# A change to a kernel

A Trainium2 kernel in raw Bass. Each change is traced through the code before it is run; then its result is given, and at the end why.

## The inputs

From the reference program:

~~~python
D_MODEL = 1024
BATCH = 1
SEQ = 256
DEPTH = 1
EPS = 1e-6
CONV_WIDTH = 4
MIX_WIDTH = 2 * D_MODEL
ATT_HEAD_DIM = 64
ATT_WIDTH = MIX_WIDTH // 4
ATT_HEADS = ATT_WIDTH // ATT_HEAD_DIM
Q_BLOCK = 128
SSD_HEAD_DIM = 64
SSD_WIDTH = MIX_WIDTH // 2
SSD_HEADS = SSD_WIDTH // SSD_HEAD_DIM
SSD_GROUPS = 2
SSD_STATE = 128
SSD_CHUNK = 128
SSD_CONV_DIM = SSD_WIDTH + 2 * SSD_GROUPS * SSD_STATE
DT_MIN = 0.001
DT_MAX = 0.1
LRU_WIDTH = MIX_WIDTH // 4
LRU_BLOCKS = 8
LRU_BLOCK_DIM = LRU_WIDTH // LRU_BLOCKS
LRU_C = 8.0
IN_SIZES = (ATT_WIDTH, ATT_WIDTH, ATT_WIDTH, ATT_WIDTH, ATT_HEADS,
            SSD_WIDTH, SSD_CONV_DIM, SSD_HEADS,
            LRU_WIDTH, LRU_WIDTH)
D_IN = sum(IN_SIZES)
DEPTH_2 = 2
MIX_WIDTH_2 = D_MODEL // 2
RET_HEAD_DIM = 128
RET_HEADS = MIX_WIDTH_2 // RET_HEAD_DIM
RET_CHUNK = 128
ROPE_BASE = 10000.0
RWKV_HEAD_DIM = 64
RWKV_HEADS = MIX_WIDTH_2 // RWKV_HEAD_DIM
DECAY_LORA = 64
AAA_LORA = 64
GATE_LORA = 128
CONV_WIDTH_2 = 3
N_GROUPS = 4
def setup_inputs(seed=0):
    out = dict(first_inputs(seed))
    for name, value in second_inputs(seed + 1).items():
        if name != "x":
            out[name + "_2"] = value
    return out
def setup_inputs(seed=0):
    import zlib
    import numpy as np
    out = dict(_drawn_inputs(seed))
    spreads = {}
    factors = {'q_norm_g': 7.177,
     'k_norm_g': 8.0,
     'ssd_conv_b': 2.712,
     'lru_b_a': 8.0,
     'lru_b_x': 8.0,
     'norm1_g_2': 4.027,
     'norm2_g_2': 4.43,
     'final_norm_g_2': 25.321,
     'b_ada_2': 3.425,
     'b_gate_2': 8.0,
     'ret_gn_g_2': 31.384,
     'rwkv_w_lora_2': 2.986,
     'rwkv_k_k_2': 200.0,
     'rwkv_k_a_2': 5.444,
     'rwkv_gn_g_2': 200.0,
     'b_router_group_2': 31.305,
     'b_router_expert_2': 21.041,
     'rwkv_w0_2': 3.062}
    for name, (base, spread) in spreads.items():
        noise = np.random.default_rng([zlib.crc32(name.encode()), seed]).standard_normal(out[name].shape)
        drawn = base * np.exp(spread * noise) if base else spread * noise
        out[name] = jnp.asarray(drawn.astype(out[name].dtype))
    for name, factor in factors.items():
        out[name] = (out[name] * factor).astype(out[name].dtype)
    return out
~~~

## The kernel

This version passes the check below. Parts that the changes do not touch are left out, as marked.

~~~python
import itertools
import math
from collections import namedtuple
from contextlib import ExitStack
import numpy as np
import concourse.bass as bass
from concourse import mybir
F32 = mybir.dt.float32
I32 = mybir.dt.int32
ALU = mybir.AluOpType
ACT = mybir.ActivationFunctionType
AX = mybir.AxisListType
P = 128
S = 256
NT = S // P
D = 1024
ND = D // P
EPS = 1e-6
LAYERS = 2
A_H, A_D = 8, 64
A_W = A_H * A_D
N_A = A_W // P
X_H, X_D, X_G = 16, 64, 2
X_W = X_H * X_D
N_X = X_W // P
X_C = X_W + 2 * X_G * P
N_C = X_C // P
L_W = 512
N_L = L_W // P
TAPS = 4
COL_Q, COL_F = 0, 4 * A_W
COL_ZX = COL_F + A_H
COL_XBC = COL_ZX + X_W
COL_DT = COL_XBC + X_C
COL_XL = COL_DT + X_H
COL_ZL = COL_XL + L_W
D_IN = COL_ZL + L_W
# ... lines 38 to 44 left out
N_E, N_G, FF = 32, 4, 512
# ... lines 46 to 50 left out
CHUNK = 64
# ... lines 52 to 55 left out
SLAB = 4096
CAP = 32
QUAD = P // CAP
# ... lines 59 to 107 left out
    at, out = 0, {}
# ... lines 109 to 112 left out
def chain(eng, sem, past=0):
# ... lines 114 to 121 left out
        self.nc, self.ctx, self.io = nc, ctx, io
# ... lines 123 to 126 left out
    def const(self, name):
        at, n = self.columns[name]
        return self.consts[:, at:at + n]
# ... lines 130 to 135 left out
        for sem in reversed(sems):
# ... lines 137 to 152 left out
ROW_F, ROWS = 32, P
def first_slabs(k):
    w_in = k.io["w_in"][0].rearrange("(k p) c -> p k c", p=P)
    w_out = k.io["w_out"][0].rearrange("(m p) c -> p m c", p=P)
    at = [COL_XBC + X_W, COL_XBC, COL_XBC + 512, COL_ZX, COL_ZX + 512, COL_Q, COL_Q + A_W, COL_XL,
          COL_Q + 2 * A_W, COL_Q + 3 * A_W, COL_ZL]
# ... lines 159 to 168 left out
ADA_STEPS = {t: [("sum", g)] for g, t in enumerate(ADA_AT)}
LATE_STEPS = [[] for _ in range(3 * ND)]
LATE_STEPS[1], LATE_STEPS[4] = [("sum", 5), ("rows", 0)], [("turn", 0)]
# ... lines 172 to 179 stand in the diff
    "state_done state_copied off_done off_added floored forget_spread forget_masked exps_done masked y_done y_stored "
    "z_silu gated squared summed ssd_ln ssd_rstd ssd_ready "
    "qk_squared qk_summed qk_ln qk_rstd qk_ready logits_done peak_done probs_done peak_chain scaled turned "
    "copied_left copied_right out_done out_copied z_att_silu att_ready "
    "lru_conv lru_exp lru_gates sigmoids rate_done tanh_done a_done square_done root_done lru_chain z_lru_silu lru_ready lru_pads "
    "out_used x_summed pos_chain reduced sines layer_rows_turned mod_chain"
# ... lines 186 to 195 left out
class First:
    def __init__(self, k, sem):
        self.k, self.nc, self.sem = k, k.nc, sem
        self.made = self.taken = self.rows = 0
# ... lines 200 to 204 left out
    def fill(self, pe, tiles):
        k, nc, sem = self.k, self.nc, self.sem
        while self.made < tiles * ND:
            t, j = self.made // ND, self.made % ND
# ... lines 209 to 221 stand in the diff
            else:
                ins = nc.tensor.matmul(k.ps[:, t % 2, 0:w], k.u_in[:, j, half * P:(half + 1) * P], slab[:, j, c:c + w],
# ... lines 224 to 229 left out
        k, nc, sem = self.k, self.nc, self.sem
# ... lines 231 to 234 left out
                    ins = nc.tensor.transpose(k.ps[:, 7, 256 + c * P:256 + (c + 1) * P], k.ada_rows[:, c * P:(c + 1) * P], k.const("ident"))
# ... lines 236 to 245 left out
    def take_sums(self, act, steps):
        k, nc, sem = self.k, self.nc, self.sem
        for kind, g in steps:
            if kind == "rows":
                act.wait_ge(sem.ada_summed, GROUPS_L)
                nc.scalar.activation(k.ada_rows[:, :], k.ps[:, 7, 0:256], ACT.Copy).then_inc(sem.ada_stored, 1)
            elif kind == "turn":
                act.wait_ge(sem.mods_turned, 1)
                out, src = turned_mods(k, 0, k.ps[:, 7, 256:512])
                nc.scalar.activation(out, src, ACT.Copy).then_inc(sem.mods_copied, 1)
# ... lines 256 to 258 left out
    def scale(self, dve, rows):
        k, nc, sem = self.k, self.nc, self.sem
        while self.rows < rows:
# ... lines 262 to 265 left out
            if n == 0:
                dve.wait_ge(sem.c_done, 1)
# ... lines 268 to 277 left out
    def store(self, act, tiles):
        k, nc, sem = self.k, self.nc, self.sem
        while self.taken < tiles:
# ... lines 281 to 304 left out
            nc.scalar.activation(out, src, ACT.Copy).then_inc(sem.stored, 1)
            self.taken += 1
def first_loads(k, f, block):
    nc, io, sem = k.nc, k.io, f.sem
# ... lines 309 to 311 left out
    def _(sp):
# ... lines 313 to 320 left out
        def slab(s):
            if SLOTS <= s < RING_SLABS + SLOTS:
                sp.wait_ge(sem.tile_done, FIRST_LAST[s - SLOTS] + 1)
            elif s >= SLOTS:
                sp.wait_ge(sem.out_used, s - SLOTS - RING_SLABS + 1)
# ... lines 326 to 334 stand in the diff
        sp.dma_start(k.consts[:, P:], io["constants"][:, P:]).then_inc(sem.consts_loaded, 16)
        sp.wait_ge(sem.rows_cleared, 1)
        for dst, src in f.small_loads:
            sp.dma_start(dst, src).then_inc(sem.small_loaded, 16)
        for dst, src in f.row_loads:
            sp.dma_start(dst, src).then_inc(sem.rows_loaded, 16)
        sp.dma_start(k.pos[:, :], io["positions_2"][0].rearrange("(o s) -> o s", o=1).broadcast_to([P, S])).then_inc(sem.rows_loaded, 16)
        for t in range(N_FIRST):
# ... lines 343 to 346 left out
            if t == 17:
                for dst, src in f.later_loads:
                    sp.dma_start(dst, src).then_inc(sem.later_loaded, 16)
# ... lines 350 to 355 left out
def first_params(k, f, block):
    nc, io, sem = k.nc, k.io, f.sem
    tile_rows = lambda ap: ap.rearrange("(r c) -> r c", c=P)
    row = lambda name: tile_rows(io[name][0])
# ... lines 360 to 364 left out
    at, cols, loads = ND, {"norm": k.cols[:, 0:ND]}, []
# ... lines 366 to 373 left out
    def _(dve):
# ... lines 375 to 378 left out
        nc.vector.memset(k.row_p[0:ROWS, 4:5], 0.0)
        nc.vector.memset(k.cs_rows[0:ROWS, :], 0.0)
# ... lines 381 to 387 stand in the diff
        nc.gpsimd.memset(k.ones[:, :], 1.0)
        nc.gpsimd.memset(k.picker[:, :], 0.0).then_inc(sem.picker_cleared, 1)
        pool.wait_ge(sem.picker_cleared, 1)
        nc.gpsimd.memset(k.picker[:, 31:32], 1.0)
        nc.gpsimd.memset(k.lru_w[:, :, :, :], 0.0).then_inc(sem.cleared, 1)
        nc.gpsimd.memset(k.xbc_raw[:, :, 0:TAPS - 1], 0.0).then_inc(sem.pads_cleared, 1)
    early = [(k.row_p[0:X_H, 0:1], "ssd_dt_bias"), (k.row_p[ROW_F:ROW_F + A_H, 0:1], "forget_b"),
             (k.row_p[0:X_H, 3:4], "ssd_a_log"), (k.row_p[0:X_H, 4:5], "ssd_d")]
    f.small_loads = [(dst, io[src][0].rearrange("(h o) -> h o", o=1)) for dst, src in early]
    later = [(k.lru_w[HALVES[h], n, :, h * 64:h * 64 + 64], io[name][0].rearrange("(j h) d e -> h d j e", h=2)[h])
             for n, name in enumerate(("lru_w_a", "lru_w_x")) for h in range(2)] + of_layers
    for l in range(LAYERS):
        for name, a, n in (("group", 0, N_G), ("expert", N_G, N_E)):
            later.append((k.w_router[:, l, :, a:a + n], io[f"w_router_{name}_2"].rearrange("l (k p) c -> l p k c", p=P)[l]))
            later.append((k.b_router[:, l, a:a + n], io[f"b_router_{name}_2"][l].rearrange("(o c) -> o c", o=1).broadcast_to([P, n])))
    f.later_loads = later
    f.n_row_loads, f.n_later_loads = len(loads) + 1, len(later)
# ... lines 405 to 458 stand in the diff
    parts.append(float(np.float32(round((2 * math.pi - parts[0]) * 2 ** 21) / 2 ** 21)))
    parts.append(2 * math.pi - parts[0] - parts[1])
# ... lines 461 to 463 left out
    dve.wait_ge(sem.rows_loaded, 16 * f.n_row_loads)
    step(nc.vector.tensor_copy(angle[:, :], k.pos[:, :]))
    dve.wait_ge(sem.consts_loaded, 32)
# ... lines 467 to 471 left out
        for part in parts:
# ... lines 473 to 481 left out
def ssd_inputs(k, f, block):
    nc, io, sem, cols = k.nc, k.io, f.sem, f.cols
# ... lines 484 to 486 left out
    def _(pe):
        f.fill(pe, 3)
        n = f.n_rows
        pe.wait_ge(sem.consts_loaded, 32)
        pe.wait_ge(sem.rows_loaded, 16 * f.n_row_loads)
        nc.tensor.transpose(k.ps[:, 2, 0:n], k.rows[0:n, :], k.const("ident")[0:n, 0:n]).then_inc(sem.rows_turned, 1)
# ... lines 493 to 498 left out
            nc.tensor.transpose(k.ps[:, 2, i * 32:(i + 1) * 32], src, k.const("ident")[0:32, 0:32])
# ... lines 500 to 510 left out
            ins = nc.tensor.transpose(k.ps[:, 5, g * P:(g + 1) * P], xc[:, N_X + g, 0:P], k.const("ident"))
# ... lines 512 to 525 left out
    def _(act):
        f.store(act, 1)
        act.wait_ge(sem.sp_neg, 1)
        nc.scalar.activation(k.soft[0:ROW_F + A_H, 1, :], k.soft[0:ROW_F + A_H, 1, :], ACT.Exp).then_inc(sem.sp_exp, 1)
        act.wait_ge(sem.small_loaded, 64)
        nc.scalar.activation(k.row_p[0:X_H, 3:4], k.row_p[0:X_H, 3:4], ACT.Exp).then_inc(sem.rate_exp, 1)
# ... lines 532 to 535 left out
        act.dma_start(io["sums"][:, :], k.cs_rows[0:X_H, :]).then_inc(sem.sums_saved, 16)
        for n, r in ((0, slice(0, P)), (P, slice(0, S))):
            act.dma_start(io["forget_sums"][:, n:n + r.stop], k.cs_rows[ROW_F:ROW_F + A_H, r]).then_inc(sem.sums_saved, 16)
# ... lines 539 to 544 left out
        act.wait_ge(sem.sums_spread, 16)
        for i in range(2):
# ... lines 547 to 552 stand in the diff
            nc.scalar.activation(dst[:, :], dst[:, :], ACT.Sin)
        act.wait_ge(sem.conv, TAPS * 8)
        nc.scalar.activation(xc[:, 0:4, :], xc[:, 0:4, :], ACT.Silu).then_inc(sem.silu, 1)
        f.store(act, 14)
        act.wait_ge(sem.conv, TAPS * 12)
        nc.scalar.activation(xc[:, 4:N_X, :], xc[:, 4:N_X, :], ACT.Silu).then_inc(sem.silu, 1)
    @block.vector
    def _(dve):
        step = chain(dve, sem.sp_chain)
        n = f.n_rows
        rows = slice(0, ROW_F + A_H)
        y, e, w, w2 = (k.soft[rows, i, :] for i in range(4))
        sp = k.sp_rows[rows, :]
        dve.wait_ge(sem.small_loaded, 64)
# ... lines 567 to 587 left out
        nc.vector.tensor_tensor(k.dec_rows[0:X_H, :], k.dec_rows[0:X_H, :], k.sp_rows[0:X_H, 0:P], ALU.mult).then_inc(sem.dec_done, 1)
# ... lines 589 to 600 left out
        dve.wait_ge(sem.pads_cleared, 1)
# ... lines 602 to 625 left out
def ssd_scan(k, f, block):
    nc, io, sem, cols = k.nc, k.io, f.sem, f.cols
# ... lines 628 to 630 left out
    square, rstd = k.ssd_square, k.ssd_rstd
# ... lines 632 to 664 left out
    def _(act):
# ... lines 666 to 672 left out
        nc.scalar.activation(k.state[:, :, :], k.ps[:, 2:4, :], ACT.Copy).then_inc(sem.state_copied, 1)
# ... lines 674 to 685 left out
        for g in range(X_G):
            zg = z[:, 4 * g:4 * g + 4, :]
            act.wait_ge(sem.stored, T_Z + 4 * g + 4)
            nc.scalar.activation(zg, zg, ACT.Silu).then_inc(sem.z_silu, 1)
# ... lines 690 to 695 left out
        for g in range(X_G):
            act.wait_ge(sem.summed, g + 1)
            nc.scalar.activation(rstd[:, g, :], k.ps[:, (4, 6)[g], 0:S], ACT.Ln, bias=k.eps[:, 0:1]).then_inc(sem.ssd_ln, 1)
            act.wait_ge(sem.ssd_ln, g + 1)
            nc.scalar.activation(rstd[:, g, :], rstd[:, g, :], ACT.Exp, scale=-0.5).then_inc(sem.ssd_rstd, 1)
# ... lines 701 to 746 left out
def attention(k, f, block):
    nc, sem, cols = k.nc, f.sem, f.cols
    q, kk, v, z, probs, probs_t = k.q, k.k_att, k.v, k.z_att, k.probs, k.probs_t
    flat = lambda t: t[:, :, :].rearrange("p j s -> p (j s)")
    mix = k.mix[:, 0:N_A, :]
# ... lines 752 to 760 left out
    def _(pe):
# ... lines 762 to 783 left out
        def turn_probs(j):
# ... lines 785 to 790 left out
                    ins = nc.tensor.transpose(k.ps[:, 4 + i, b * P:(b + 1) * P], probs[:, j % 2, i, b * P:(b + 1) * P], k.const("ident"))
            ins.then_inc(sem.turned, 1)
        def heads_out(j):
            pe.wait_ge(sem.copied_left, j + 1)
            pe.wait_ge(sem.copied_right, j + 1)
            if j:
                pe.wait_ge(sem.out_copied, j)
# ... lines 798 to 814 left out
    def _(act):
# ... lines 816 to 820 left out
        for n in range(2):
# ... lines 822 to 826 left out
            nc.scalar.activation(sq, sq, ACT.Exp, scale=-0.5).then_inc(sem.qk_rstd, 1)
        f.store(act, T_V)
        for j in range(N_A + 2):
# ... lines 830 to 835 left out
            if 1 <= j <= N_A:
                act.wait_ge(sem.turned, j)
                if j >= 3:
                    act.wait_ge(sem.out_done, j - 2)
                nc.scalar.activation(probs_t[:, (j - 1) % 2, 1, :], k.ps[:, 5, 0:3 * P], ACT.Copy).then_inc(sem.copied_right, 1)
            f.store(act, done(j))
    @block.vector
    def _(dve):
        step = chain(dve, sem.peak_chain)
        step(nc.vector.tensor_scalar(cols["q_norm"], cols["q_norm"], A_D ** -0.5, None, ALU.mult))
        for n, (t, gain) in enumerate(((kk, "k_norm"), (q, "q_norm"))):
            dve.wait_ge(sem.qk_rstd, n + 1)
            nc.vector.scalar_tensor_tensor(flat(t), flat(t), cols[gain], k.qk_square[:, n, :], ALU.mult, ALU.mult).then_inc(sem.qk_ready, 1)
        f.scale(dve, 36)
        for j in range(N_A + 2):
# ... lines 851 to 861 left out
            if 1 <= j <= N_A:
                dve.wait_ge(sem.turned, j)
# ... lines 864 to 866 left out
            if j >= 2:
                dve.wait_ge(sem.out_done, j - 1)
                nc.vector.tensor_copy(mix[:, j - 2, :], k.ps[:, 6, 0:S]).then_inc(sem.out_copied, 1)
# ... lines 870 to 879 left out
    nc, sem, cols = k.nc, f.sem, f.cols
# ... lines 881 to 893 left out
def modulation_turned(k, f, pe):
    nc, sem = k.nc, f.sem
    pe.wait_ge(sem.later_loaded, 16 * f.n_later_loads)
    pe.wait_ge(sem.sigmoids, 4)
    for g, n in enumerate(f.layer_rows):
        ins = nc.tensor.transpose(k.ps[:, 1, g * P:g * P + n], k.layer_rows[0:n, g, :], k.const("ident")[0:n, 0:n])
    ins.then_inc(sem.layer_rows_turned, 1)
def modulation(k, f, dve):
    nc, sem = k.nc, f.sem
# ... lines 903 to 905 left out
        ins = nc.vector.tensor_copy(k.layer_cols[:, g * P:g * P + n], k.ps[:, 1, g * P:g * P + n])
# ... lines 907 to 912 left out
def layer_modulation(k, dve, l, step):
    mod, cols = k.mod[:, l, :], k.cols_2[l]
    step(dve.tensor_tensor(mod, k.mods[:, l * 6 * ND:(l + 1) * 6 * ND], cols["b_ada"], ALU.add))
    for n, name in enumerate(("norm1", "norm2")):
        scale = mod[:, (3 * n + 1) * ND:(3 * n + 2) * ND]
        ins = dve.scalar_tensor_tensor(scale, scale, 1.0, cols[name], ALU.add, ALU.mult)
# ... lines 919 to 931 left out
def lru_and_out(k, f, block):
    nc, io, sem, cols = k.nc, k.io, f.sem, f.cols
    r, gate, a, t, xc, z = k.lru_r, k.lru_gate, k.lru_a, k.lru_t, k.lru_xc, k.z_lru
    mix = k.mix
# ... lines 936 to 938 left out
    def _(pe):
        pe.wait_ge(sem.lru_conv, TAPS * N_L)
        pe.wait_ge(sem.later_loaded, 16 * f.n_later_loads)
        pe.wait_ge(sem.stored, N_FIRST)
        for n in range(2 * N_L):
            if n == 6:
                pe.wait_ge(sem.sigmoids, 2)
# ... lines 946 to 958 stand in the diff
            if n in ready:
                pe.wait_ge(*ready[n])
            slab = f.slab(RING_SLABS + n, D)
# ... lines 962 to 968 stand in the diff
                    ins.then_inc(sem.x_summed, 1)
            if n < 3:
# ... lines 971 to 974 left out
    def _(act):
        f.store(act, N_FIRST)
        act.wait_ge(sem.stored, N_FIRST)
        nc.scalar.activation(z[:, :, :], z[:, :, :], ACT.Silu).then_inc(sem.z_lru_silu, 1)
        nc.scalar.activation(k.z_att[:, :, :], k.z_att[:, :, :], ACT.Silu).then_inc(sem.z_att_silu, 1)
# ... lines 980 to 989 left out
        nc.scalar.activation(a[:, :, :], r[:, :, :], ACT.Exp, scale=-1.0).then_inc(sem.a_done, 1)
        act.wait_ge(sem.square_done, 1)
        nc.scalar.activation(t[:, :, :], t[:, :, :], ACT.Sqrt).then_inc(sem.root_done, 1)
# ... lines 993 to 1001 stand in the diff
        sp, e, w1, w2, rate = (k.lru_small[:, i, :] for i in range(5))
# ... lines 1003 to 1006 left out
        f.scale(dve, 50)
        dve.wait_ge(sem.z_att_silu, 1)
        dve.wait_ge(sem.out_copied, N_A)
        nc.vector.tensor_tensor(mix[:, 0:N_A, :], mix[:, 0:N_A, :], k.z_att[:, :, :], ALU.mult).then_inc(sem.att_ready, 1)
# ... lines 1011 to 1021 left out
        f.scale(dve, 58)
# ... lines 1023 to 1026 left out
            ins = nc.vector.tensor_tensor_scan(r[:, j, :], a[:, j, :], gate[:, j, :], 0.0, ALU.mult, ALU.add)
        step(ins)
# ... lines 1029 to 1037 stand in the diff
    def at(name, kb, shape, dt=F32):
        end[0] = max(end[0], kb + math.prod(shape) / 256)
        return k.nc.alloc_sbuf_tensor_at(name, [P, *shape], dt, offset=base + int(kb * 1024))
    k.u_in, k.mix = at("u", 0, [ND, S]), at("mix", 8, [MIX // P, S])
    k.ada_ring, k.ada_sum = at("ada_ring", 24, [ADA_SLOTS, ADA_ROWS, ADA_COLS]), at("ada_sum", 48, [2, ADA_COLS])
    k.x_junk = at("x_squares", 8, [NT, D])
# ... lines 1044 to 1046 left out
    k.ada_rows, k.rows, k.cols = at("ada_rows", 57.5, [256]), at("rows", 58.5, [P]), at("cols", 59, [P])
    k.w_dtf, k.dtf = at("w_dtf", 59.5, [ND, ROW_F + A_H]), at("dt_and_f", 60.75, [S])
    k.sp_rows, k.cs_rows, k.dec_rows = at("softplus", 61.75, [S]), at("sums", 62.75, [S]), at("decay_rows", 63.75, [P])
    k.tok, k.neg_cs = at("by_token", 64.25, [5, 32]), at("neg_sums", 64.875, [2, 32])
# ... lines 1051 to 1057 stand in the diff
    k.soft, k.k_att = at("soft", 73.75, [4, S]), at("k_att", 73.75, [N_A, S])
    k.xbc_raw, k.x_dt, k.x_dec = at("xbc_raw", 77.75, [N_C, S + TAPS - 1]), at("x_dt", 77.75, [NT, X_H, X_D]), at("x_dec", 85.75, [X_H, X_D])
# ... lines 1060 to 1062 left out
    k.v, k.z_att = at("v", 90, [NT, A_W]), at("z_att", 94, [N_A, S])
    k.b_tok, k.cb = at("b_tok", 102.25, [X_G, P]), at("cb", 103.25, [4, P])
    k.state, k.q = at("ssd_state", 105.25, [X_G, 512]), at("q", 105.25, [N_A, S])
    k.y_off, k.grow = at("y_off", 109.25, [N_X, P]), at("grow", 113.25, [N_X, P])
    k.qk_square = at("qk_square", 109.25, [2, D])
    k.probs_t = at("probs_t", 109.25, [2, 2, 3 * P])
    k.lmat, k.z_lru = at("lmat", 117.25, [2, 2, NT, P]), at("z_lru", 117.25, [N_L, S])
    k.ssd_rstd = at("ssd_rstd", 121.25, [X_G, S])
    k.cs_wide, k.forget_wide = at("sums_wide", 123.25, [X_H, S]), at("forget_wide", 123.25, [A_H, 3 * P])
# ... lines 1072 to 1078 stand in the diff
    k.mix_loaded = [nc.alloc_semaphore(name=f"mix_slot{i}_loaded") for i in range(SLOTS)]
    one = [nc.alloc_semaphore(name=n) for n in FIRST_SIGNALS]
    ring = [nc.alloc_semaphore(name=f"ring{i}_loaded") for i in range(SLOTS)]
# ... lines 1082 to 1095 left out
STEPS = QUAD * SLAB // 8
def expert_rows(io, l, g, part, first=0, count=4):
    rows = io[("w_exp_gate_2", "w_exp_up_2", "w_exp_down_2")[g % 3]][l, part, g // 3, :, first:first + count, :, :]
# ... lines 1099 to 1123 left out
IN_TILES = [(0, 0, P, None), (0, P, P, None)]
# ... lines 1125 to 1145 left out
def turn(nc, k, out, src, half, by="ident_64"):
    return nc.tensor.matmul(out, src, k.const(by)[half, :], start=True, stop=True)
class Layer:
    def __init__(self, k, l, sems):
        self.k, self.l, self.nc = k, l, k.nc
        self.sem = sems
# ... lines 1152 to 1164 left out
    def products(self, pe, upto):
        k, nc = self.k, self.nc
        while self.made < upto:
            t, j = self.made // ND, self.made % ND
            s, c, w, half = IN_TILES[t]
# ... lines 1170 to 1214 left out
def layer_params(k):
    io = k.io
    tile_rows = lambda ap: ap.rearrange("(r c) -> r c", c=P)
    where, loads, used = [], [], []
    for l in range(LAYERS):
        row = lambda name: tile_rows(io[name][l])
# ... lines 1221 to 1228 left out
        at, place = 2 * P * l, {}
# ... lines 1230 to 1244 left out
def layer_loads(k, y, block):
    l, sem, past, io = y.l, y.sem, y.past, k.io
    slabs = mix_slabs_2(k, l)
    @block.sync
    def _(sp):
# ... lines 1250 to 1262 left out
        def load_steps(i, first, count, loaded):
            g, part = i // 2, i % 2
            sp.dma_start(half_place(k, i)[:, first * STEPS:(first + count) * STEPS], expert_rows(io, l, g, part, first, count)
                         ).then_inc(loaded, 16)
# ... lines 1267 to 1300 left out
        for i in range(SLOTS):
# ... lines 1302 to 1305 left out
            half, first = ((3, 2), (4, 0), (4, 2))[slot]
            load_steps(half, first, 2, sem.half_loaded[half])
# ... lines 1308 to 1324 left out
def norm_in(k, y, block):
    nc, sem, past = k.nc, y.sem, y.past
    mod = k.mod[:, y.l, :]
    @block.scalar
    def _(act):
        squares(k, y, act)
        act.wait_ge(sem.mean_done, past.mean_done + 1)
        nc.scalar.activation(k.rstd[:, :], k.ps[:, 2, 0:S], ACT.Ln, bias=k.eps[:, 0:1]).then_inc(sem.ln_done, 1)
        act.wait_ge(sem.ln_done, past.ln_done + 1)
        nc.scalar.activation(k.rstd[:, :], k.rstd[:, :], ACT.Exp, scale=-0.5).then_inc(sem.rstd_done, 1)
# ... lines 1335 to 1343 left out
    def _(dve):
# ... lines 1345 to 1349 left out
        dve.wait_ge(sem.rstd_done, past.rstd_done + 1)
# ... lines 1351 to 1360 left out
def router_products(k, y, pe):
    sem = y.sem
    if y.l:
        pe.wait_ge(sem.shift_ready, 1)
    sums, rows = k.ps[:, 1, 0:N_G + N_E], k.ps[:, 1, 64:64 + 2 * ND]
    pe.matmul(sums, k.ones[:, 0:P], k.shift_sum[:, :], start=True, stop=True, skip_group_check=True).then_inc(sem.shift_done, 1)
    spread = k.spread_mod[:, :, :].rearrange("p (n j) c -> p n j c", n=2)
    at = k.columns["by_8"][0] + P - P // ND
    for j in range(ND):
        ins = pe.matmul(rows, k.consts[:, at - P // ND * j:at - P // ND * j + P], spread[:, :, j, :], start=False,
                        stop=j == ND - 1, skip_group_check=True)
# ... lines 1372 to 1377 left out
    sem = y.sem
# ... lines 1379 to 1385 left out
    sem = y.sem
# ... lines 1387 to 1400 left out
    sem = y.sem
# ... lines 1402 to 1406 left out
        ins = pe.matmul(k.ps[r, LATE_BANKS[g], 0:256], row_picker(k, ADA_FIRST - GROUPS_L + g), k.late_sum[g][:, i * 256:(i + 1) * 256],
                        start=True, stop=True)
    ins.then_inc(sem.ada_summed, 1)
def late_add(k, y, dve, g):
    sem = y.sem
# ... lines 1412 to 1422 left out
    sem, past = y.sem, y.past
# ... lines 1424 to 1428 left out
    sem, past = y.sem, y.past
# ... lines 1430 to 1441 left out
    sem, past = y.sem, y.past
# ... lines 1443 to 1446 left out
        ins = pe.matmul(k.ps[:, 2, 0:S], k.const("mean_d"), k.h[:, j, :], start=n == 0, stop=n == 4)
    ins.then_inc(sem.mean_done, 1)
def rwkv_inputs(k, y, block):
    nc, sem, past, cols = k.nc, y.sem, y.past, k.cols_2[y.l]
# ... lines 1451 to 1563 left out
        at = chunks(cs[:, :, :])
# ... lines 1565 to 1609 left out
def rwkv_chunks(k, y, block):
    nc, sem, past = k.nc, y.sem, y.past
# ... lines 1612 to 1752 left out
        place(nc.scalar.activation, 1, ACT.Copy, scale=k.const("in_half_32")[:, 1:2]).then_inc(sem.base_placed, 1)
# ... lines 1754 to 1785 left out
    def _(dve):
# ... lines 1787 to 1797 left out
        diag, turned, neg, x = k.base_diag, k.base_turned, k.base_neg, k.base_inv
# ... lines 1799 to 1820 left out
        product, half = k.base_products[:, :], k.base_half[:, :]
        n = 2
        while n < BASE:
            tops = range(0, BASE, 2 * n)
            for left in (True, False):
                for a in tops:
                    old, new = slice(a, a + n), slice(a + n, a + 2 * n)
                    part = half[:, a * n // 2:a * n // 2 + n * n].rearrange("p (i j) -> p i j", i=n)
# ... lines 1829 to 1840 left out
                for a in tops:
                    old, new = slice(a, a + n), slice(a + n, a + 2 * n)
                    part = half[:, a * n // 2:a * n // 2 + n * n].rearrange("p (i j) -> p i j", i=n)
# ... lines 1844 to 1868 left out
        for c in range(NC):
# ... lines 1870 to 1872 left out
            if c < NC - 1:
                dve.wait_ge(sem.s_done, past.s_done + c + 1)
                scale = k.chunk_ends[:, c, :].rearrange("p (b i o) -> p b i o", b=2, o=1).broadcast_to([P, 2, 2, CHUNK])
# ... lines 1876 to 1878 left out
def rwkv_norm(k, y, block):
    nc, sem, past, cols = k.nc, y.sem, y.past, k.cols_2[y.l]
# ... lines 1881 to 1883 left out
    rstd = k.gram[:, 1, :, :, :, :].rearrange("p a b c d -> p (a b c d)")
# ... lines 1885 to 1902 left out
        nc.scalar.activation(rstd, rstd, ACT.Exp, scale=-0.5).then_inc(sem.rw_rstd, 1)
# ... lines 1904 to 1918 left out
def retention(k, y, block):
    nc, sem, past, cols = k.nc, y.sem, y.past, k.cols_2[y.l]
    rot, tmp, sc, p = k.rot, k.rot_tmp, k.ret_scores, k.p_ret
    rows, sq, rstd = tmp[:, 0:4, :], tmp[:, 4:8, :], rot[:, 0:4, :]
# ... lines 1923 to 1969 left out
        nc.scalar.activation(rstd, rstd, ACT.Exp, scale=-0.5).then_inc(sem.ret_rstd, 1)
# ... lines 1971 to 1994 left out
        at = k.columns["decay_0"][0]
# ... lines 1996 to 2032 left out
    nc, sem, past, cols = k.nc, y.sem, y.past, k.cols_2[y.l]
# ... lines 2034 to 2146 left out
def rest_loads(k, y, sp):
    io, l, rest = k.io, y.l, y.sem.rest[y.l]
    wide = k.rest_wide
    with overflow(k, y, sp):
# ... lines 2151 to 2155 left out
        with sp.Fori(0, N_QUAD) as q:
            for i in range(QUAD):
                sp.wait_ge(rest.products, q * (2 * QUAD) + (2 * i + 2))
                for part in range(2):
                    half = [k.ring[:, n, part * SLAB // 2:(part + 1) * SLAB // 2].rearrange("p (j c) -> p j c", j=4)
# ... lines 2161 to 2165 left out
def rest_products(k, y, pe):
    nc, sem, past, rest = k.nc, y.sem, y.past, y.sem.rest[y.l]
    h2, gu = k.h2, k.rest_gu
    loaded = (rest.gate_loaded, rest.up_loaded, rest.down_loaded)
# ... lines 2170 to 2173 left out
            ins = nc.tensor.transpose(k.ps[:, 0, t * P:(t + 1) * P], k.rest[:, t, :], k.const("ident"))
# ... lines 2175 to 2208 left out
def rest_sums(k, y, dve):
    nc, rest = k.nc, y.sem.rest[y.l]
    h2, wide, gate, gu = k.h2, k.rest_wide, k.rest_gate, k.rest_gu
    shift, gain = k.row_mod[:, y.l, 0, :], k.row_mod[:, y.l, 1, :]
# ... lines 2213 to 2233 left out
def add_experts(k, y, block):
    nc, sem, past = k.nc, y.sem, y.past
    gain = k.mod[:, y.l, 5 * ND:6 * ND]
# ... lines 2237 to 2248 left out
def router(k, y, block):
    nc, sem, past = k.nc, y.sem, y.past
# ... lines 2251 to 2263 left out
        both = mask[:, :, :].rearrange("p t e -> p (t e)")
# ... lines 2265 to 2273 left out
    def _(act):
        act.wait_ge(sem.rstd_done, past.rstd_done + 2)
        for b in range(2):
            for t in range(NT):
                c = slice(b * 512 // ND, (b + 1) * 512 // ND)
                ins = nc.scalar.activation(h2_tok[:, t, :, c],
                                           k.ps[:, 4 + 2 * t + b, :].rearrange("p (c j) -> p j c", j=ND), ACT.Copy,
                                           scale=k.token_rstd[:, t:t + 1])
# ... lines 2282 to 2338 left out
        ins = dve.tensor_tensor(k.pick[:, q % 2, t, :, :], slot, number, ALU.is_equal)
    ins.then_inc(y.sem.picked, 1)
def router_rest(k, y, dve):
    nc, sem, past = k.nc, y.sem, y.past
# ... lines 2343 to 2362 left out
        ins = nc.vector.tensor_tensor(weight[:, t, :].rearrange("p (g e) -> p g e", g=N_G), by_place, in_group, ALU.mult)
# ... lines 2364 to 2367 left out
def experts(k, y, block):
    nc, sem, past, l = k.nc, y.sem, y.past, y.l
    rows, gu, gu_t, y_rows = k.gathered, k.gu, k.gu_t, k.y_rows
# ... lines 2371 to 2373 left out
    shift, gain = k.row_mod[:, l, 0, :], k.row_mod[:, l, 1, :]
    @block.tensor
    def _(pe):
# ... lines 2377 to 2388 left out
        def loaded(g, part):
            i = 2 * g + part
            pe.wait_ge(sem.half_loaded[i % PLACES], half_landed(i) + l * HALVES_LANDED[i % PLACES])
        def step_of_four(bank, left, half, at, j, last):
            rows = half[:, j * STEPS:(j + 1) * STEPS].rearrange("p (e c) -> p e c", e=QUAD)
# ... lines 2394 to 2406 left out
                ins = nc.tensor.transpose(k.ps[:, 2, t * P:(t + 1) * P], picks[:, q % 2, t, :], k.const("ident"))
            if l == 0 and q == LATE_TURN:
                for c in range(2):
                    ins = nc.tensor.transpose(k.ps[:, 2, 256 + c * P:256 + (c + 1) * P], k.rest_t[:, c * P:(c + 1) * P], k.const("ident"))
            ins.then_inc(sem.scatter_turned, 1)
        def scatter_rows(q, tiles):
            for j in tiles:
                if j % 4 == 0:
                    pe.wait_ge(sem.y_rows_stored, past.y_rows_stored + 2 * q + j // 4 + 1)
                ins = nc.tensor.matmul(k.ps[:, 4 + j // 2, j % 2 * S:(j % 2 + 1) * S], y_rows[:, j, :],
                                       scatter[:, q % 2, :], start=q == 0 and j % 2 == 0, stop=q == N_QUAD - 1,
                                       skip_group_check=True)
# ... lines 2419 to 2425 left out
        for q in range(N_QUAD):
# ... lines 2427 to 2431 left out
            for half, ready in enumerate((sem.rows_left, sem.rows_right)):
# ... lines 2433 to 2443 left out
                four(0, rows[:, q % 2, :, :], halves[0][half], 4 * half, half == 1).then_inc(sem.halves_used, 1)
            for half in range(2):
                loaded(3 * q + 1, half)
                four(1, rows[:, q % 2, :, :], halves[1][half], 4 * half, half == 1).then_inc(sem.halves_used, 1)
# ... lines 2448 to 2456 left out
                ins = nc.tensor.transpose(k.ps[:, 0, f * P:(f + 1) * P], gu_cols[:, f, :], k.const("ident"))
# ... lines 2458 to 2484 left out
    def _(act):
# ... lines 2486 to 2497 left out
        for q in range(N_QUAD):
# ... lines 2499 to 2503 left out
            nc.scalar.activation(gu[:, :], k.ps[:, 0, :], ACT.Silu).then_inc(sem.act_done, 1)
# ... lines 2505 to 2515 left out
            nc.scalar.activation(out[:, 0:512], k.ps[:, 1, :], ACT.Copy).then_inc(sem.y_rows_stored, 1)
# ... lines 2517 to 2521 left out
            nc.scalar.activation(out[:, 512:D], k.ps[:, 0, :], ACT.Copy).then_inc(sem.y_rows_stored, 1)
# ... lines 2523 to 2574 left out
    def at(name, kb, shape, dt=F32):
        return k.nc.alloc_sbuf_tensor_at(name, [P, *shape], dt, offset=base + int(kb * 1024))
# ... lines 2577 to 2665 left out
    k.picker, k.c_silu = k.sb("row_picker", [P, 63]), k.sb("c_silu", [P, ND])
# ... lines 2667 to 2669 left out
    nc, io = k.nc, k.io
# ... lines 2671 to 2695 left out
def final_spread(k, y, pe):
    gain = k.cols_2[0]["final"]
    for j in range(ND):
        ins = pe.matmul(k.ps[:, 2 + j // 4, j % 4 * P:(j % 4 + 1) * P], gain[:, j:j + 1].broadcast_to([P, P]), k.const("ident"),
                        start=True, stop=True)
# ... lines 2701 to 2707 left out
def finish(k, y, block):
    nc, io, sem, past = k.nc, k.io, y.sem, y.past
    cols = lambda b: slice(b * 512, (b + 1) * 512)
    turned = lambda b, t: k.ps[:, 2 + 2 * b + t, :]
    @block.scalar
    def _(act):
# ... lines 2714 to 2720 left out
        nc.scalar.activation(k.final_rstd[:, :], k.final_rstd[:, :], ACT.Ln, bias=k.eps[:, 0:1], scale=1.0 / D).then_inc(sem.ln_done, 1)
        act.wait_ge(sem.ln_done, past.ln_done + 3)
        nc.scalar.activation(k.final_rstd[:, :], k.final_rstd[:, :], ACT.Exp, scale=-0.5).then_inc(sem.rstd_done, 1)
        act.wait_ge(sem.rstd_done, past.rstd_done + 3)
        act.wait_ge(sem.final_scaled, 4)
        for b in range(2):
            out = k.y_tok[:, 1, cols(b)]
            nc.scalar.activation(out, out, ACT.Copy, scale=k.final_rstd[:, 1:2]).then_inc(sem.final_right, 1)
# ... lines 2729 to 2733 left out
    def _(dve):
# ... lines 2735 to 2742 left out
        dve.wait_ge(sem.rstd_done, past.rstd_done + 3)
# ... lines 2744 to 2748 left out
    def _(sp):
        for b in range(2):
            for t, copied in enumerate((sem.final_left, sem.final_right)):
# ... lines 2752 to 2763 left out
        k.rstd = k.sb("rstd", [P, S])
        k.ps = ctx.enter_context(nc.psum_tensor("ps", [P, 8, 512], F32))
# ... lines 2766 to 2777 left out
def kernel(**inputs):
    import concourse.bacc as bacc
    from concourse.bass_utils import run_bass_kernel_spmd
    nc = bacc.Bacc("TRN2", target_bir_lowering=False, num_devices=1, dynamic_dma_scratch_size=1024)
# ... lines 2782 to 2787 stand in the diff
    for name in ("w_exp_gate_2", "w_exp_up_2"):
        a = arrays[name].reshape(LAYERS, N_QUAD, QUAD, P, 2, 4, FF)
        arrays[name] = np.ascontiguousarray(a.transpose(0, 4, 1, 3, 5, 2, 6))
    a = arrays["w_exp_down_2"].reshape(LAYERS, N_QUAD, QUAD, P, N_F, 2, D // 2)
    arrays["w_exp_down_2"] = np.ascontiguousarray(a.transpose(0, 5, 1, 3, 4, 2, 6))
    io = {name: nc.dram_tensor(f"in_{name}", a.shape, mybir.dt.from_np(a.dtype), kind="ExternalInput").ap()
          for name, a in arrays.items()}
    io["out"] = nc.dram_tensor("out", (1, S, D), F32, kind="ExternalOutput").ap()
    io["sums"] = nc.dram_tensor("ssd_sums", (X_H, S), F32, kind="Internal").ap()
# ... lines 2797 to 2801 left out
~~~

## The check

Each version is built for the chip and then run in the instruction-level simulator with its race detector on. The run must end, and the outputs must be finite and agree with the reference within bounds. A version can fail by a data race, a semaphore race, a deadlock, NaN or inf, wrong values, a read of memory that it has not written, or a refusal by the build. The simulator fills memory that was never written with NaN and refuses most reads of bytes that still belong to an earlier tile.

## Change 1, to the kernel above

~~~diff
--- before.py
+++ after.py
@@ -172,8 +172,8 @@
 LATE_STEPS[14], LATE_STEPS[22] = [("sum", 6)], [("sum", 7), ("keep", 0)]
 ada_steps = lambda t: ADA_STEPS[t] if t in ADA_STEPS else []
 FIRST_SIGNALS = (
-    "x_loaded ident_loaded consts_loaded dtf_loaded norm_loaded c_loaded rows_loaded small_loaded later_loaded "
-    "cleared picker_cleared rows_cleared dtf_cleared pads_cleared x_squared rstd_ln rstd_done diag_done gain_turned gain_copied u_turned u_left u_right "
+    "x0_loaded x1_loaded ident_loaded consts_loaded dtf_loaded norm_loaded c_loaded rows_loaded small_loaded later_loaded "
+    "cleared picker_cleared rows_cleared pads_cleared x_squared rstd_ln rstd_done rstd_spread rstd_kept gain_turned gain_copied raw_turned raw_kept u_done "
     "c_done rows_turned rows_copied tile_done stored ada_step ada_summed ada_stored mods_turned mods_copied "
     "sp_neg sp_exp rate_exp sp_chain scans_done dec_exp dec_done dt_turned dt_copied ncs_done "
     "sums_saved sums_spread grow_done cb_done cb_copied b_turned b_copied conv silu x_turned x_copied scaled_x "
@@ -209,13 +209,15 @@
             s, c, w, half = FIRST_TILES[t]
             if j == 0:
                 if s < 0:
-                    pe.wait_ge(sem.dtf_loaded, 32)
+                    pe.wait_ge(sem.dtf_loaded, 16)
                 elif FIRST_TILES[t - 1][0] != s:
                     self.wait_slab(pe, s)
                 if t >= 2:
                     pe.wait_ge(sem.stored, t - 1)
             if t == 0:
-                pe.wait_ge((sem.u_left, sem.u_right)[j % 2], j // 2 + 1)
+                pe.wait_ge(sem.u_done, j + 1)
+            if t < 2 and j == 0:
+                pe.wait_ge(sem.raw_kept, t + 1)
             slab = k.w_dtf if s < 0 else self.slab(s, 512)
             if half is None:
                 ins = nc.tensor.matmul(k.ps[0:w, t % 2, 0:S], slab[:, j, c:c + w], k.u_in[:, j, :], start=j == 0, stop=j == ND - 1)
@@ -326,9 +328,9 @@
             n, c = slabs[s].shape[1:]
             sp.dma_start(k.ring[:, s % SLOTS, :].rearrange("p (k c) -> p k c", k=n), slabs[s]).then_inc(sem.ring_loaded[s % SLOTS], 16)
         x_tok = io["x"][0].rearrange("(t p) d -> p t d", p=P)
-        for t in range(NT):
-            sp.dma_start(k.x_tok[:, t, :], x_tok[:, t, :]).then_inc(sem.x_loaded, 16)
         sp.dma_start(k.consts[:, 0:P], io["constants"][:, 0:P]).then_inc(sem.ident_loaded, 16)
+        for t, loaded in enumerate((sem.x0_loaded, sem.x1_loaded)):
+            sp.dma_start(k.x_tok[:, t, :], x_tok[:, t, :]).then_inc(loaded, 16)
         slab(0)
         slab(1)
         sp.dma_start(k.first_consts[:, :], io["first_constants"]).then_inc(sem.consts_loaded, 16)
@@ -381,7 +383,6 @@
         nc.vector.memset(k.dec_rows[0:32, :], 0.0).then_inc(sem.rows_cleared, 1)
     @block.gpsimd
     def _(pool):
-        nc.gpsimd.memset(k.w_dtf[:, :, :], 0.0).then_inc(sem.dtf_cleared, 1)
         nc.gpsimd.memset(k.eps[:, 0:1], EPS)
         nc.gpsimd.memset(k.eps[:, 1:2], 1e-5)
         nc.gpsimd.memset(k.eps[:, 2:3], 64e-5)
@@ -405,54 +406,55 @@
 def first_norm(k, f, block):
     nc, io, sem = k.nc, k.io, f.sem
     gain = k.cols[:, 0:ND]
+    of_token = lambda t: (sem.x0_loaded, sem.x1_loaded)[t]
+    turned = lambda j: k.ps[:, min(j, 6), j // 7 * S:j // 7 * S + S]
+    rstd = k.ps[:, 7, S:2 * S]
     @block.scalar
     def _(act):
+        act.dma_start(k.rows[0:ND, :], io["norm_g"][0].rearrange("(r c) -> r c", c=P)).then_inc(sem.norm_loaded, 16)
+        act.dma_start(k.w_dtf[:, :, :], io["w_dtf"].rearrange("p (k c) -> p k c", k=ND)).then_inc(sem.dtf_loaded, 16)
         act.dma_start(k.c_raw[:, :], io["c_2"][0].rearrange("(p j) -> p j", j=ND)).then_inc(sem.c_loaded, 16)
-        act.dma_start(k.rows[0:ND, :], io["norm_g"][0].rearrange("(r c) -> r c", c=P)).then_inc(sem.norm_loaded, 16)
-        act.wait_ge(sem.dtf_cleared, 1)
-        w_in = io["w_in"][0].rearrange("(k p) c -> p k c", p=P)
-        act.dma_start(k.w_dtf[:, :, 0:X_H], w_in[:, :, COL_DT:COL_DT + X_H]).then_inc(sem.dtf_loaded, 16)
-        act.dma_start(k.w_dtf[:, :, ROW_F:ROW_F + A_H], w_in[:, :, COL_F:COL_F + A_H]).then_inc(sem.dtf_loaded, 16)
-        act.wait_ge(sem.c_loaded, 16)
-        act.wait_ge(sem.cleared, 1)
-        nc.scalar.activation(k.c_silu[:, :], k.c_raw[:, :], ACT.Silu).then_inc(sem.c_done, 1)
         nc.scalar.preload_act_table_set("natural_log_exp_and_others")
         for t in range(NT):
-            act.wait_ge(sem.x_loaded, 16 * NT)
+            act.wait_ge(of_token(t), 16)
             ins = nc.scalar.activation(k.x_junk[:, t, :], k.x_tok[:, t, :], ACT.Square, accum_out=k.x_rstd[:, t:t + 1])
         ins.then_inc(sem.x_squared, 1)
         act.wait_ge(sem.x_squared, 1)
+        act.wait_ge(sem.cleared, 1)
         nc.scalar.activation(k.x_rstd[:, :], k.x_rstd[:, :], ACT.Ln, bias=k.eps[:, 0:1], scale=1.0 / D).then_inc(sem.rstd_ln, 1)
         act.wait_ge(sem.rstd_ln, 1)
         nc.scalar.activation(k.x_rstd[:, :], k.x_rstd[:, :], ACT.Exp, scale=-0.5).then_inc(sem.rstd_done, 1)
-        act.wait_ge(sem.gain_copied, 1)
-        for j in range(1, ND, 2):
-            act.wait_ge(sem.u_turned, j + 1)
-            nc.scalar.activation(k.u_in[:, j, :], k.ps[:, j, 0:S], ACT.Copy, scale=gain[:, j:j + 1]).then_inc(sem.u_right, 1)
+        for j in range(ND):
+            act.wait_ge(sem.raw_turned, min(j, ND - 2) + 1)
+            nc.scalar.activation(k.x[:, j, :], turned(j), ACT.Copy).then_inc(sem.raw_kept, 1)
     @block.tensor
     def _(pe):
         pe.wait_ge(sem.ident_loaded, 16)
         pe.wait_ge(sem.norm_loaded, 16)
         nc.tensor.transpose(k.ps[:, 7, 0:ND], k.rows[0:ND, :], k.const("ident")[0:ND, 0:ND]).then_inc(sem.gain_turned, 1)
+        for t in range(NT):
+            pe.wait_ge(of_token(t), 16)
+            for j in range(ND):
+                ins = nc.tensor.transpose(turned(j)[:, t * P:(t + 1) * P], k.x_tok[:, t, j * P:(j + 1) * P], k.const("ident"))
+                if t == NT - 1 and j != ND - 2:
+                    ins.then_inc(sem.raw_turned, 1)
         pe.wait_ge(sem.gain_copied, 1)
-        pe.wait_ge(sem.diag_done, 1)
-        for j in range(ND):
-            for t in range(NT):
-                ins = nc.tensor.matmul(k.ps[:, j, t * P:(t + 1) * P], k.x_tok[:, t, j * P:(j + 1) * P], k.diag[:, t, :],
-                                       start=True, stop=True)
-            ins.then_inc(sem.u_turned, 1)
+        pe.wait_ge(sem.rstd_done, 1)
+        for t in range(NT):
+            ins = nc.tensor.matmul(rstd[:, t * P:(t + 1) * P], k.x_rstd[:, t:t + 1].broadcast_to([P, P]), k.const("ident"),
+                                   start=True, stop=True)
+        ins.then_inc(sem.rstd_spread, 1)
     @block.vector
     def _(dve):
         dve.wait_ge(sem.gain_turned, 1)
         nc.vector.tensor_copy(gain, k.ps[:, 7, 0:ND]).then_inc(sem.gain_copied, 1)
-        dve.wait_ge(sem.rstd_done, 1)
-        for t in range(NT):
-            ins = nc.vector.tensor_scalar(k.diag[:, t, :], k.const("ident"), k.x_rstd[:, t:t + 1], None, ALU.mult)
-        ins.then_inc(sem.diag_done, 1)
         dve.wait_ge(sem.gain_copied, 1)
-        for j in range(0, ND, 2):
-            dve.wait_ge(sem.u_turned, j + 1)
-            nc.vector.tensor_scalar(k.u_in[:, j, :], k.ps[:, j, 0:S], gain[:, j:j + 1], None, ALU.mult).then_inc(sem.u_left, 1)
+        dve.wait_ge(sem.rstd_spread, 1)
+        nc.vector.tensor_copy(k.rstd[:, :], k.ps[:, 7, S:2 * S]).then_inc(sem.rstd_kept, 1)
+        dve.wait_ge(sem.rstd_kept, 1)
+        for j in range(ND):
+            nc.vector.scalar_tensor_tensor(k.u_in[:, j, :], turned(j), gain[:, j:j + 1], k.rstd[:, :], ALU.mult, ALU.mult
+                                           ).then_inc(sem.u_done, 1)
 def rotation_tables(k, f, dve):
     nc, sem = k.nc, f.sem
     parts = [6.28125]
@@ -547,6 +549,8 @@
             nc.scalar.activation(k.grow[HALVES[i], :, :], k.cs_wide[HALVES[i], i::2, P:S], ACT.Exp).then_inc(sem.grow_done, 1)
         act.wait_ge(sem.conv, TAPS * 4)
         nc.scalar.activation(xc[:, N_X:N_C, :], xc[:, N_X:N_C, :], ACT.Silu).then_inc(sem.silu, 1)
+        act.wait_ge(sem.c_loaded, 16)
+        nc.scalar.activation(k.c_silu[:, :], k.c_raw[:, :], ACT.Silu).then_inc(sem.c_done, 1)
         f.store(act, 11)
         act.wait_ge(sem.reduced, 1)
         for dst in (k.sin, k.cos):
@@ -946,13 +950,7 @@
             ins = nc.tensor.matmul(gate_ps(n), k.lru_w[:, n // N_L, n % N_L, :], xc[:, n % N_L, :], start=True, stop=True)
             if n % 2:
                 ins.then_inc(sem.lru_gates, 1)
-            if n == 5:
-                pe.wait_ge(sem.out_copied, N_A)
-                for j in range(ND):
-                    for half in range(NT):
-                        nc.tensor.matmul(k.ps[:, 3 + j // 2, j % 2 * S + half * P:j % 2 * S + (half + 1) * P],
-                                         k.x_tok[:, half, j * P:(j + 1) * P], k.const("ident"),
-                                         start=j % 2 == 0 and half == 0, stop=False, skip_group_check=True)
+        pe.wait_ge(sem.out_copied, N_A)
         ready = {0: (sem.ssd_ready, 1), 2: (sem.att_ready, 1), 3: (sem.lru_ready, 1)}
         for n, row in enumerate(OUT_ROWS):
             f.wait_slab(pe, RING_SLABS + n)
@@ -962,7 +960,7 @@
             for j in range(ND):
                 for m in range(4):
                     ins = nc.tensor.matmul(k.ps[:, 3 + j // 2, j % 2 * S:(j % 2 + 1) * S], slab[:, m, j * P:(j + 1) * P],
-                                           mix[:, 4 * row + m, :], start=False, stop=n == 3 and m == 3, skip_group_check=True)
+                                           mix[:, 4 * row + m, :], start=n == 0 and m == 0 and j % 2 == 0, stop=n == 3 and m == 3, skip_group_check=True)
                 if n < 3:
                     f.modulate(pe, LATE_STEPS[n * ND + j])
                 if n == 3 and j % 2:
@@ -993,9 +991,6 @@
         nc.scalar.preload_act_table_set("natural_log_exp_and_others")
         for step in LATE_STEPS[ND:]:
             f.take_sums(act, step)
-        for b in (1, 3):
-            act.wait_ge(sem.x_summed, b + 1)
-            nc.scalar.activation(k.x[:, 2 * b:2 * b + 2, :].rearrange("p j s -> p (j s)"), k.ps[:, 3 + b, :], ACT.Copy)
     @block.vector
     def _(dve):
         step = chain(dve, sem.lru_chain)
@@ -1029,9 +1024,10 @@
         nc.vector.tensor_tensor(mix[:, N_A + N_X:, :], r[:, :, :], z[:, :, :], ALU.mult).then_inc(sem.lru_ready, 1)
         modulation(k, f, dve)
         f.scale(dve, ND * ADA_FIRST)
-        for b in (0, 2):
+        for b in range(ND // 2):
             dve.wait_ge(sem.x_summed, b + 1)
-            nc.vector.tensor_copy(k.x[:, 2 * b:2 * b + 2, :].rearrange("p j s -> p (j s)"), k.ps[:, 3 + b, :])
+            part = k.x[:, 2 * b:2 * b + 2, :].rearrange("p j s -> p (j s)")
+            nc.vector.tensor_tensor(part, part, k.ps[:, 3 + b, :], ALU.add)
 def first_memory(k):
     base = (k.nc.sbuf_base + 31) // 32 * 32
     end = [0]
@@ -1051,7 +1047,6 @@
     k.row_p, k.c_raw, k.d_pairs = at("row_params", 65.125, [8]), at("c", 65.1875, [ND]), at("d_pairs", 65.25, [N_X])
     k.x_rstd, k.lru_small = at("x_rstd", 65.3125, [NT]), at("lru_small", 65.375, [5, N_L])
     k.peak, k.total = at("peak", 65.5, [N_A, 2, 2]), at("total", 65.5625, [N_A, 2, 2])
-    k.diag = at("rstd_diagonal", 66.75, [NT, P])
     k.layer_rows, k.pos = at("layer_rows", 67.75, [LAYERS * 2, P]), at("positions", 117.25, [S], I32)
     k.angle, k.turns = at("angle", 118.25, [S]), at("turns", 119.25, [S])
     k.lru_w = at("lru_w", 69.75, [2, N_L, P])
@@ -1072,7 +1067,7 @@
     k.lru_r, k.lru_gate = at("lru_r", 105.25, [N_L, S]), at("lru_gate", 73.75, [N_L, S])
     k.lru_t, k.lru_a = at("lru_t", 77.75, [N_L, S]), at("lru_a", 109.25, [N_L, S])
     assert end[0] * 1024 <= RING_AT, end
-    k.x_tok = k.x[:, :, :].rearrange("p j s -> p (j s)").rearrange("p (t d) -> p t d", t=NT)
+    k.x_tok = at("x_by_token", 24, [NT, D])
 def first_block(k):
     nc = k.nc
     first_memory(k)
@@ -2782,6 +2777,10 @@
     arrays = {name: np.ascontiguousarray(inputs[name]) for name in INPUTS}
     for name, pieces in (("constants", constants()), ("first_constants", first_constants())):
         arrays[name] = np.concatenate(list(pieces.values()), axis=1)
+    w = arrays["w_in"].reshape(ND, P, D_IN).transpose(1, 0, 2)
+    arrays["w_dtf"] = np.zeros((P, ND, ROW_F + A_H), np.float32)
+    arrays["w_dtf"][:, :, 0:X_H], arrays["w_dtf"][:, :, ROW_F:] = w[:, :, COL_DT:COL_DT + X_H], w[:, :, COL_F:COL_F + A_H]
+    arrays["w_dtf"] = arrays["w_dtf"].reshape(P, ND * (ROW_F + A_H))
     a = arrays["w_ada_2"].reshape(LAYERS, P, ND // ADA_ROWS, ADA_ROWS, N_ADA // LAYERS, ADA_COLS)
     arrays["w_ada_2"] = np.ascontiguousarray(a.transpose(0, 4, 2, 1, 3, 5)).reshape(
         LAYERS, N_ADA // LAYERS, ND // ADA_ROWS, P, ADA_ROWS * ADA_COLS)
~~~

### Trace

1. The diff, in order.
- `FIRST_SIGNALS`: adds `x0_loaded`, `x1_loaded`, `rstd_spread`, `rstd_kept`, `raw_turned`, `raw_kept`, `u_done`; drops `x_loaded`, `dtf_cleared`, `diag_done`, `u_turned`, `u_left`, `u_right`.
- `fill`: `dtf_loaded` 32 becomes 16; tile 0 waits on `u_done`; tiles 0 and 1 wait on `raw_kept`.
- `first_loads`: identity first, then the two halves of x, one semaphore each.
- `first_params`: the Pool memset of `w_dtf` goes.
- `first_norm`: raw x transposed into PSUM banks 0 to 6, rstd spread in bank 7, ACT copies into `k.x`, DVE makes `u_in`.
- `ssd_inputs`: the `c_silu` activation moves here.
- `lru_and_out`: x no longer enters PSUM through identity matmuls; `start` moves to the first output product; DVE adds PSUM to `k.x`.
- `first_memory`: `diag` goes; `x_tok` becomes `at("x_by_token", 24, [NT, D])`.
- Host: `w_dtf` is packed.

2. Host packing. `w_in` becomes [8, 128, D_IN], then [128, 8, D_IN]. Columns 0:16 take DT, 32:40 take F, and the rest are zero, so the removed memset is replaced by zeros in the DMA. One DMA fills all of [P, 8, 40], hence 16. `io` is built from `arrays` afterwards, so `io["w_dtf"]` exists. Closed.

3. Transposes. `turned(j)` is bank j, columns 0:256, for j=0..6, and bank 6, columns 256:512, for j=7. At t=0 no increment occurs. At t=1, j=0..5 give counts 1..6, j=6 is skipped, and j=7 gives 7. ACT waits for min(j, 6)+1: 1 for j=0, 4 for j=3, 7 for both j=6 and j=7. The last increment comes after j=6 in PE order, and the Trainium skill's TensorE page states that matmuls complete in program order. Does ACT read bank 6 while PE still writes j=7 there? No, the skipped increment prevents it.

4. Bank 7. The gain transpose writes 0:8 and DVE copies it, raising `gain_copied`. PE waits for that before the rstd matmuls write 256:512 of the same bank. DVE waits for `rstd_spread`, copies into `k.rstd`, then waits for `rstd_kept` before reading it. The matmul gives out[m, n] = sum over p of rstd[p]·ident[p, n] = rstd[n], the per-token factor on every partition. The broadcast stationary operand has the form that `final_spread` uses for its gain. Both matmuls start their own columns and neither accumulates afterwards. The product x·gain·rstd equals the old `u_in`. `scalar_tensor_tensor` has one PSUM tensor, an SBUF scalar and an SBUF tensor, which is legal.

5. Do the ACT copies and the DVE products meet in one bank? ACT reads banks 0..6 after issuing its Exp; DVE reads the same banks after `rstd_kept`, and no semaphore orders the pair. The PSUM page says that simultaneous reads by two engines in one bank and quadrant also collide on silicon. By time, DVE starts only after Exp completes, two PE matmuls run and a DVE copy runs. ACT needs about 186 + 0.833·256 = 399 ns per copy, and DVE about (120+256)/0.96 = 392 ns, so DVE trails by roughly one or two tiles if `raw_turned` is already full. At j=6 and j=7 both use bank 6: ACT occupies it for two copies, and DVE arrives about three tiles' time after leaving j=3. With a lag near one copy, DVE at j=6 can coincide with ACT at j=7. Both accesses are reads, so no bytes are at stake for a data race; a strict bank check could still object. This remains a risk.

6. Tile reuse. Tile 0 at j=0 needs `u_done` 1 and `raw_kept` 1, so bank 0 has been left by both readers. At j=7 it needs `u_done` 8. Tile 1 at j=0 needs `raw_kept` 2, and `u_done` 8 has already been passed. Tile 2 needs `stored` 1. That increment comes from `f.store(act, 1)`, behind all eight ACT copies on a strict FIFO engine. The next transpose, into bank 2 after `f.fill(pe, 3)`, therefore follows all raw copies. Closed.

7. ACT's start. `k.eps` is used as the Ln bias; `act.wait_ge(sem.cleared, 1)` now precedes Ln, and `cleared` is raised after the eps memsets on Pool. Each x half has its own semaphore, so 16 means that half landed. `x_rstd` is complete at `rstd_done` before PE reads it. No PE wait feeds back into these ACT waits before `gain_copied`, which needs only the two small loads. Closed.

8. The moved `c_silu`. DVE scaling waits for `c_done`, which now needs `conv` 16 and `sums_spread`. Could DVE reach `f.scale` before producing that conv, and hang? The printed calls, `f.scale(dve, 36)` in attention and 50, 58 and `ND * ADA_FIRST` later, all come after `ssd_inputs`. Earlier calls, and the tiles in `ADA_AT`, are in left-out lines. On the printed calls there is no cycle. `c_raw` at 65.1875 is 32 bytes, ending at 65.21875, and meets no printed neighbour.

9. The new `x_tok`. It occupies 24 to 32 KiB, while `ada_ring` begins at 24 KiB. Readers of `x_tok` are the squares and the PE transposes, all finished before `u_done` 1. Do ring loads land earlier? The ring loads are in left-out lines (the SP loop has four left-out lines after `for t in range(N_FIRST)`). Any load behind a `slab(s)` with SLOTS ≤ s < RING_SLABS + SLOTS is safe, since that waits for `tile_done`, which follows `u_done`. A load issued before that wait, and behind no such wait of its own, would have nothing ordering it against the x reads. The deciding lines are left out, so this stays open. `x_junk` at 8 to 16 does not overlap `x_tok`, and the allocation does not raise the end.

10. `k.x` now holds raw x until the last add. Earlier it held x by token until the identity matmuls, so it was already reserved through most of the block. ACT writes it in `first_norm`. DVE's add comes after `x_summed`, which is behind PE waits on `stored`, behind those ACT writes.

11. Output sums. For n=0, j=0, m=0, `start` clears bank 3's bits and writes columns 0:256. m=1..3 accumulate. j=1, m=0 finds its columns' bits clear and overwrites, as the PSUM page states for `first_mm` over a bank. j=2 starts bank 4, and j=6 starts bank 6. n=1..3 add. The `out_copied` wait is kept, now ahead of the output loop. The old identity products wrote banks 3 to 6 after n=5 with no sigmoid wait, so the gates do not need those banks.

12. The final add. `x_summed` rises at j=1, 3, 5, 7; DVE waits b+1 for bank 3+b, b=0..3. Each add covers two x columns, 512 elements, matching the bank. ACT's share is removed with its waits, and the result is x plus the sum. Closed.

13. Weighing: values, counts and operand rules hold. The riskiest new access is the x load into 24..32 KiB beside the ada ring, safe where ring loads follow `sp.wait_ge(sem.tile_done, FIRST_LAST[s - SLOTS] + 1)`; whether all do is not printed. Second is the unordered pair of bank reads, and third the later `c_done`. None is shown to fail by the printed lines, so the forecast is a pass, with a data race as the leading alternative.

Verdict before the run: it passes the check (chance of passing: 60 in 100).

### Result

The version failed with a data race.

~~~text
PsumBankConflict: PSUM bank conflict (core 0): DVE READ(ps) and the earlier Activation READ(ps) both use PSUM bank 0, partitions 0-31, and nothing orders them: the earlier instruction is Activation instruction #8 and engine DVE is only synchronized with Activation instructions through #7.
Prior Instruction I-303 : ACT Activation wait:S[raw_turned]>=1 out=[dt.float32@x_4_set:[[2048, 128], [1, 256]]] in=[dt.float32@ps_set:[[4096, 128], [1, 256]], 0, 1, 0] func=ActivationFunctionType.Copy  update:S[raw_kept]++1
Current Instruction I-353 : DVE TensorScalarPtr wait:S[rstd_kept]>=1 out=[dt.float32@u_50_set:[[2048, 128], [1, 256]]] in=[dt.float32@ps_set:[[4096, 128], [1, 256]], dt.float32@cols_58_set:[[128, 128], [1, 1]], dt.float32@rstd_6_set:[[256, 128], [1, 256]]] op0=AluOpType.mult reverse0=False op1=AluOpType.mult reverse1=False apply_transpose=False is_tensor_scalar_addr=False is_scalar_tensor_tensor=True is_tensor_tensor_scan=False negate_second_output=False  update:S[u_done]++1
~~~

## Trying a fix

Step 5 of the trace found this unordered pair: I-353 waits only for `rstd_kept`, while I-303, reading bank 0, raises `raw_kept`. Making DVE wait on `raw_kept` orders every bank; tile 6 must wait for 8, because ACT's tile 7 copy also reads bank 6.

~~~diff
--- before.py
+++ after.py
@@ -454,4 +454,5 @@
         dve.wait_ge(sem.rstd_kept, 1)
         for j in range(ND):
+            dve.wait_ge(sem.raw_kept, j + 1 if j < ND - 2 else ND)
             nc.vector.scalar_tensor_tensor(k.u_in[:, j, :], turned(j), gain[:, j:j + 1], k.rstd[:, :], ALU.mult, ALU.mult
                                            ).then_inc(sem.u_done, 1)
~~~

Each DVE product now follows the last ACT read of its bank: counts 1 to 6 for banks 0 to 5, and 8 for both tiles of bank 6. `raw_kept` reaches 8 from ACT copies that wait only for PE transposes, so no cycle arises. `u_done` then also implies that ACT has left the bank. What remains is a fault hidden so far, chiefly `x_by_token` over `ada_ring`, whose loads stand in left-out lines, or the later `c_done`. Chance of passing: 77 in 100.

The patched version passed the check.

The run confirms the cause and the cure in the simulator; the patched version was not run on a chip. It gives up the overlap of DVE's product with ACT's copy in a bank, but keeps the change. The `raw_kept` wait in `fill` is now redundant. "wait only for PE transposes" is false: the copies also queue behind the x loads, `cleared` and Exp, none of which needs the new wait.

## Why change 1 failed

The deciding rule comes from the message and the PSUM page: two engines on one bank and quadrant conflict, reads against reads included, so a semaphore must order them. The kernel before the change split `j` by parity, so in those loops ACT and DVE read different banks.

A chip would be harmed if the reads overlap: the page reports a collision error and wrong data. The failed version was not run on a chip.

The trace in hindsight. Step 5 found the pair and then set it aside: "no bytes are at stake for a data race; a strict bank check could still object." The page cited in that same step says reads against reads collide, and estimated durations are not an order. Its arithmetic also slips: from the end of j=3 to j=6 there are two DVE products (j=4 and j=5), not three. The reported pair is in bank 0, not the bank 6 pair that the step singled out.

Step 13's "None is shown to fail by the printed lines" is therefore false.

Step 9 holds as stated, and so does step 13's condition that ring loads behind the `tile_done` wait are safe: that wait in `slab` is there for `k.ring`, but it also holds back every load that SP issues behind it. `x_tok` shares its address with `ada_ring`, and whether all of that ring's loads stand behind the wait is not printed. The patched version keeps that placement and the later `c_done`, and passes the simulator.

To carry over. When a change lets two engines access one PSUM bank, look for semaphores that order each pair, or for disjoint banks or 32-partition quadrants; that both only read, or that one seems to trail, closes nothing.
